# A change to a kernel

A Trainium2 kernel in raw Bass. Each change is traced through the code before it is run; then its result is given, and at the end why.

## The inputs

From the reference program:

~~~python
D_MODEL = 1024
BATCH = 1
SEQ = 256
DEPTH = 1
D_CONV = D_MODEL
CONV_WIDTH = 31
N_HEADS = 8
HEAD_DIM = 64
V_DIM = 2 * HEAD_DIM
ROT_DIM = HEAD_DIM // 4
ROPE_THETA = 500000.0
Q_BLOCK = 128
QK_W = N_HEADS * 2 * HEAD_DIM
V_W = N_HEADS * V_DIM
N_EXPERTS = 32
TOP_K = 4
D_FF = D_MODEL
SWIGLU_ALPHA = 1.702
SWIGLU_LIMIT = 7.0
EPS = 1e-6
IN_COLS = 2 * D_CONV + 2 * QK_W + V_W + 2 * D_MODEL
kernel_name = 'hybrid_conformer_diffattn_moe_block'
_drawn_inputs = setup_inputs
def setup_inputs(seed: int = 0) -> dict:
    key = jax.random.key(seed)
    ks = jax.random.split(key, 32)
    f32 = jnp.float32
    L = DEPTH
    def nrm(k, shape, scale):
        return jax.random.normal(k, shape, f32) * scale
    return {
        'x': nrm(ks[0], (BATCH, SEQ, D_MODEL), 1.0),
        'c': nrm(ks[1], (BATCH, D_MODEL), 1.0),
        'positions': (jnp.arange(SEQ, dtype=jnp.int32)[None, :]
                      + jax.random.randint(ks[2], (BATCH, 1), 0, 1024, dtype=jnp.int32)),
        'w_ada': nrm(ks[3], (L, D_MODEL, 6 * D_MODEL), 0.5 * D_MODEL ** -0.5),
        'b_ada': nrm(ks[4], (L, 6 * D_MODEL), 0.02),
        'norm1_g': 1.0 + nrm(ks[5], (L, D_MODEL), 0.1),
        'w_in': nrm(ks[6], (L, D_MODEL, IN_COLS), D_MODEL ** -0.5),
        'conv_w': nrm(ks[7], (L, CONV_WIDTH, D_CONV), CONV_WIDTH ** -0.5),
        'conv_b': nrm(ks[8], (L, D_CONV), 0.02),
        'conv_ln_g': 1.0 + nrm(ks[9], (L, D_CONV), 0.1),
        'conv_ln_b': nrm(ks[10], (L, D_CONV), 0.02),
        'w_conv_out': nrm(ks[11], (L, D_CONV, D_MODEL), D_CONV ** -0.5),
        'b_conv_out': nrm(ks[12], (L, D_MODEL), 0.02),
        'q_norm_g': 1.0 + nrm(ks[13], (L, HEAD_DIM), 0.1),
        'k_norm_g': 1.0 + nrm(ks[14], (L, HEAD_DIM), 0.1),
        'lambda_q1': nrm(ks[15], (L, HEAD_DIM), 0.1),
        'lambda_k1': nrm(ks[16], (L, HEAD_DIM), 0.1),
        'lambda_q2': nrm(ks[17], (L, HEAD_DIM), 0.1),
        'lambda_k2': nrm(ks[18], (L, HEAD_DIM), 0.1),
        'subln_g': 1.0 + nrm(ks[19], (L, V_DIM), 0.1),
        'w_attn_out': nrm(ks[20], (L, V_W, D_MODEL), V_W ** -0.5),
        'b_gate': nrm(ks[21], (L, 2 * D_MODEL), 0.02),
        'w_o': nrm(ks[22], (L, D_MODEL, D_MODEL), D_MODEL ** -0.5),
        'norm2_g': 1.0 + nrm(ks[23], (L, D_MODEL), 0.1),
        'w_router': nrm(ks[24], (L, D_MODEL, N_EXPERTS), D_MODEL ** -0.5),
        'b_router': nrm(ks[25], (L, N_EXPERTS), 0.01),
        'w_up': nrm(ks[26], (L, N_EXPERTS, D_MODEL, 2 * D_FF), D_MODEL ** -0.5),
        'b_up': nrm(ks[27], (L, N_EXPERTS, 2 * D_FF), 0.02),
        'w_down': nrm(ks[28], (L, N_EXPERTS, D_FF, D_MODEL), D_FF ** -0.5),
        'b_down': nrm(ks[29], (L, N_EXPERTS, D_MODEL), 0.02),
    }
def setup_inputs(seed=0):
    import zlib
    import numpy as np
    out = dict(_drawn_inputs(seed))
    spreads = {}
    factors = {'conv_b': 6.231,
     'conv_ln_g': 3.539,
     'conv_ln_b': 8.0,
     'b_conv_out': 6.887,
     'q_norm_g': 4.637,
     'k_norm_g': 5.349,
     'lambda_q1': 6.327,
     'lambda_k1': 8.0,
     'lambda_q2': 6.476,
     'lambda_k2': 8.0,
     'subln_g': 2.964,
     'b_gate': 8.0,
     'b_router': 4.571,
     'b_up': 8.0,
     'b_down': 8.0}
    for name, (base, spread) in spreads.items():
        noise = np.random.default_rng([zlib.crc32(name.encode()), seed]).standard_normal(out[name].shape)
        drawn = base * np.exp(spread * noise) if base else spread * noise
        out[name] = __import__('jax').numpy.asarray(drawn.astype(out[name].dtype))
    for name, factor in factors.items():
        out[name] = (out[name] * factor).astype(out[name].dtype)
    return out
~~~

## The kernel

This version passes the check below. Parts that the changes do not touch are left out, as marked.

~~~python
import math
from contextlib import ExitStack
import concourse.bass as bass
from concourse import mybir
F32 = mybir.dt.float32
BF16 = mybir.dt.bfloat16
I32 = mybir.dt.int32
U32 = mybir.dt.uint32
ALU = mybir.AluOpType
ACT = mybir.ActivationFunctionType
AX = mybir.AxisListType.X
P = 128
T = 256
TT = T // P
D = 1024
KD = D // P
NB = 512
HEADS = 8
HD = 64
VD = 128
ROT = 16
HALF = ROT // 2
THETA = 500000.0
TAPS = 31
PAD = TAPS - 1
EXPERTS = 32
# ... lines 27 to 32 stand in the diff
PARTS = 5
MEAN_AT, VAR_AT = 2, 4
ALPHA = 1.702
LIMIT = 7.0
LAM_INIT = 0.2
SUBLN = 1.0 - LAM_INIT
BLOCKF = KD * NB
RING = 6
NSLOT = 11
# ... lines 42 to 51 left out
def build(nc, x, c, positions, w_ada, b_ada, norm1_g, w_in, conv_w, conv_b, conv_ln_g, conv_ln_b,
# ... lines 53 to 55 left out
    with ctx:
        def sb(name, shape, dt=F32):
            return ctx.enter_context(nc.sbuf_tensor(name, shape, dt))
        def sem(name):
            return ctx.enter_context(nc.semaphore(name))
# ... lines 61 to 68 left out
        unit_ends = sb("unit_ends", [1, EXPERTS], I32)
# ... lines 70 to 98 left out
        ada_bias = early[:, 0:3 * NB].rearrange("p (g n) -> p g n", g=3)
        convw_rows = early[:, 4 * NB:4 * NB + 2 * P].rearrange("p (a c) -> p a c", a=2)
        norm2_rows = early[0:4, 5 * NB:5 * NB + T]
        col_rows = early[0:64, 6 * NB:6 * NB + P]
        lam_in = early[:, 3200:3456].rearrange("p (i e) -> p i e", i=4)
        qk_g = early[:, 3456:3584].rearrange("p (i e) -> p i e", i=2)
        rot = early[:, 3584:3840].rearrange("p (i g j) -> p i g j", i=4, g=8)
        rope = early[:, 3840:3968].rearrange("p (i t j) -> p i t j", i=8, t=TT)
        qk_sq = early[:, 4 * NB:5 * NB]
        x1T = buf_d
        area_q = buf_d[:, :, :].rearrange("p a b -> p (a b)")
# ... lines 110 to 124 stand in the diff
        lgT_sb = area_k[:, 64:64 + T]
# ... lines 126 to 136 stand in the diff
        gate2 = area_k[:, 1616:1616 + NB]
        xg_scale, xg_shift = (area_k[:, 2128 + KD * i:2128 + KD * i + KD].rearrange("p (g r) -> p r g", r=2) for i in range(2))
        rstd2 = area_k[:, 2144:2144 + TT]
        ebias = late[0:3 * EXPERTS, :].bitcast(BF16)
        ebias_f, ebias_r = (slot(HEAD_SLOT, D * i, D * i + D)[0:3 * EXPERTS, :] for i in range(2))
        modrow2 = late[:, 0:2 * NB].rearrange("p (a n) -> p a n", a=2)
# ... lines 143 to 157 left out
        thr = small([EXPERTS, T // SLOTS])
        above = small([EXPERTS, T // SLOTS])
# ... lines 160 to 189 left out
        iota_e = small([P, UCOLS])
        iota_s = small([P, GROUPS, SLOTS])
# ... lines 192 to 194 left out
        PS = [ctx.enter_context(nc.psum_tensor(f"bank{i}", [P, NB], F32)) for i in range(8)]
        UP, GX, DOWN, TR = PS[0], PS[1], PS[2], PS[3]
        Y = [[PS[4], PS[5]], [PS[6], PS[7]]]
        blk_full = [sem(f"blk_full{i}") for i in range(RING)]
        w_full = [sem(f"w_full{i}") for i in range(NSLOT)]
        chunk_used = [sem(f"chunk{j}_used") for j in range(CHUNKS)]
        in_c, in_x, in_rows, in_cols, in_small, in_bias, in_moe, in_eb, in_rows2 = (
            sem(n) for n in ("in_c", "in_x", "in_rows", "in_cols", "in_small", "in_bias", "in_moe",
                             "in_eb", "in_rows2"))
        made = sem("constants_made")
        zeroed = sem("bias_rows_zeroed")
        c_ready, ada_done, xT_done = (sem(n) for n in ("c_ready", "ada_done", "xT_done"))
        place_ready, ends_ready, warm = sem("place_ready"), sem("ends_ready"), sem("sqrt_table_warm")
        conv_in = [sem(f"conv_rows{i}_in") for i in range(4)]
        row_done, row_kept, col_done, mod1_ready, vec_done, quarter_done, lo_full, lo_free = (
            sem(n) for n in ("row_done", "row_kept", "col_done", "mod1_ready", "vec_done", "quarter_done",
                             "lo_full", "lo_free"))
        xn_ready, h1T_low, h1T_high = (sem(n) for n in ("xn_ready", "h1T_low", "h1T_high"))
        bank_full = [sem(f"bank_full{i}") for i in range(4)]
        bank_free = [sem(f"bank_free{i}") for i in range(4)]
        glu_sig, qk_ready, rope_ready, rope_arg = (sem(n) for n in ("glu_sig", "qk_ready", "rope_ready", "rope_arg"))
        act_step, dve_step, x_ssq = sem("act_step"), sem("dve_step"), sem("x_ssq")
        sc_full, s_max, exp_done, pa_ready, o_ready = (
            sem(n) for n in ("sc_full", "s_max", "exp_done", "pa_ready", "o_ready"))
        on_ready, lam_arg = (
            sem(n) for n in ("on_ready", "lam_arg"))
        conv_done, csq_ready, ln_ready, sw_sig, swish_ready = (
            sem(n) for n in ("conv_done", "csq_ready", "ln_ready", "sw_sig", "swish_ready"))
        gate_ready, mixed, h_sq, h_rms, ws_ready, b2_done, pos0_ready = (
            sem(n) for n in ("gate_ready", "mixed", "h_sq", "h_rms", "ws_ready", "b2_done", "pos0_ready"))
        lg_ready, tw_ready, routed_ready, comb_ready, m_ready, oh_ready, units_ready = (
# ... lines 226 to 233 stand in the diff
        out_left, out_right, stored, u_step = sem("out_left"), sem("out_right"), sem("stored"), sem("u_step")
        def block_of(w, col):
            return w[0, :, col:col + NB].rearrange("(k p) n -> p k n", p=P)
        def ada_block(col, i):
            return w_ada[0, :, col:col + 4 * NB].rearrange("(p k) n -> p k n", k=KD)[:, 2 * i:2 * i + 2, :]
        FIRST_ADA, FIRST_CONV = (0, 2, 3, 5), (1, 4)
# ... lines 240 to 244 left out
        blocks += [ada_block(4 * NB, i) for i in range(4)]
        QK0 = len(blocks)
        blocks += [block_of(w_in, NB * i) for i in range(4, 8)]
        ADA0[1] = len(blocks)
        blocks += [ada_block(8 * NB, i) for i in range(4)]
        V0 = len(blocks)
        blocks += [block_of(w_in, NB * i) for i in range(8, 10)]
        GATE0 = len(blocks)
        blocks += [block_of(w_in, NB * i) for i in range(10, 14)]
        COUT0 = len(blocks)
        blocks += [block_of(w_conv_out, 0), block_of(w_conv_out, NB)]
        AOUT0 = len(blocks)
        blocks += [block_of(w_attn_out, 0), block_of(w_attn_out, NB)]
        WO0 = len(blocks)
        blocks += [block_of(w_o, 0), block_of(w_o, NB)]
# ... lines 260 to 275 left out
        def chunk_slot(e, j):
            return (CHUNKS * e + j) % NSLOT
        def chunk_landed(e, j):
            return 16 * ((CHUNKS * e + j) // NSLOT + 1)
        def wslot(e, j):
            return slot(SLOT_ORDER[chunk_slot(e, j)])
        def up_chunk(e, g):
            return wslot(e, g).rearrange("p (r n) -> p r n", r=2)
        def down_chunk(e, h):
            return wslot(e, 4 + h).rearrange("p (g r n) -> p g r n", g=2, r=2)
        def up_group(flat, g):
            return flat.rearrange("p (h c b q) -> p h b c q", h=2, b=2, q=4)[:, g // 2, g % 2, :, :]
# ... lines 288 to 310 left out
        OT_USE = use_of["oT", 0]
# ... lines 312 to 317 left out
        units_bank, units_full = PS[END_USE % 4], sem("units_full")
# ... lines 319 to 347 left out
            return PS[4 + k] if k < 4 else bank(CONV_USE + k)
        def full(eng, use):
            eng.wait_ge(bank_full[use % 4], use // 4 + 1)
        def freed(eng, use):
            eng.wait_ge(bank_free[use % 4], use // 4 + 1)
# ... lines 353 to 358 stand in the diff
            sp.dma_start(cT[:], c.rearrange("b (p k) -> p (b k)", k=KD)).then_inc(in_c, 16)
            sp.dma_start(x_tok[:], x[0].rearrange("(t p) d -> p t d", p=P)).then_inc(in_x, 16)
            for i in range(4):
                for m in range(2):
                    n, dst, src = first_ada(i, m)
                    sp.dma_start(dst, src).then_inc(blk_full[place(n)], 16)
                for h in range(2):
                    src = w_in[0, T * i:T * i + T, D * h:D * h + NB].rearrange("(k p) n -> p k n", p=P)
                    sp.dma_start(first_conv(i)[:, :, h, :], src).then_inc(conv_in[i], 16)
                if i == 0:
                    sp.wait_ge(zeroed, 1)
                    for m in range(2):
                        rows = b_ada[0, D * m:D * m + D].rearrange("(i j c) -> j i c", i=4, j=2)
                        dst = ada_bias[64 * m:64 * m + 64:32, 0, :].rearrange("j (i c) -> j i c", i=4)
                        sp.dma_start(dst, rows).then_inc(in_rows, 16)
            for n, src in enumerate(blocks):
# ... lines 375 to 377 left out
                dst = blk(n, src.shape[1])
                for half in range(parts_of(n)):
                    pair = parts_of(n) == 2
                    sp.dma_start(dst[:, :, T * half:T * half + T] if pair else dst,
                                 src[:, :, half, :] if pair else src).then_inc(blk_full[place(n)], 16)
            def load_chunk(e, j):
                if j < 4:
                    src = w_up[0, e, 2 * P * j:2 * P * j + 2 * P, :].rearrange("(p r) n -> p (r n)", r=2)
                    dst = wslot(e, j)
                else:
                    src = w_down[0, e, NB * (j - 4):NB * (j - 4) + NB, :].rearrange("(p r) n -> p (r n)", r=4)
                    dst = wslot(e, j)
                sp.dma_start(dst, src).then_inc(w_full[chunk_slot(e, j)], 16)
# ... lines 391 to 411 left out
            for e in range(EXPERTS - 1):
                end = sp.value_load(unit_ends[0:1, e:e + 1], min_val=e + 1, max_val=UCOLS - 1)
                for j in range(CHUNKS):
                    n = CHUNKS * e + j + NSLOT
                    if n < CHUNKS * EXPERTS:
                        sp.wait_ge(chunk_used[j], end)
                        load_chunk(n // CHUNKS, n % CHUNKS)
            for tt in range(TT):
                sp.wait_ge(out_left, tt + 1)
                sp.dma_start(out[0, tt * P:(tt + 1) * P, 0:NB], x_tok[:, tt, 0:NB]).then_inc(stored, 16)
            sp.wait_ge(stored, 16 * 2 * TT)
        @block.gpsimd
        def _(pool):
            g = nc.gpsimd
            n = 0
            def step(ins):
                nonlocal n
                n += 1
                ins.then_inc(made, 1)
                pool.wait_ge(made, n)
# ... lines 432 to 457 left out
            step(g.iota(iota_e[:], pattern=[[1, UCOLS]], base=0, channel_multiplier=0,
                        allow_small_or_imprecise_dtypes=True))
            step(g.iota(iota_s[:], pattern=[[0, GROUPS], [1, SLOTS]], base=0, channel_multiplier=0,
# ... lines 461 to 467 left out
            def parts(dst, src, rest, sem_, n):
                part(g.tensor_copy(dst[0:96, :], src[0:96, :]), sem_, n + 1)
                part(g.tensor_tensor(rest[0:96, :], src[0:96, :], dst[0:96, :], ALU.subtract), sem_, n + 2)
                for q in (1, 2):
                    rows = slice(32 * q, 32 * q + 32)
                    part(g.tensor_copy(dst[rows, :], rest[rows, :]), sem_, n + 2 + q)
                part(g.tensor_tensor(dst[64:96, :], rest[64:96, :], dst[64:96, :], ALU.subtract), sem_, n + PARTS)
# ... lines 475 to 477 left out
            for piece in range(3):
                src = b_up[0, :, D * piece:D * piece + D] if piece < 2 else b_down[0]
                dst = ebias[:, D * piece:D * piece + D]
                for q in range(3):
                    pool.dma_start(ebias_f[32 * q:32 * q + 32, :], src).then_inc(in_eb, 16)
                if piece == 0:
                    pool.wait_ge(swish_ready, KD)
                    for i in range(2):
                        for q in range(4):
                            pool.dma_start(gate1[32 * q:32 * q + 32, NB * i:NB * i + NB],
# ... lines 488 to 491 left out
                    pool.wait_ge(mod_ready, 16 * 12)
                pool.wait_ge(in_eb, 48 * (piece + 1))
                parts(dst, ebias_f, ebias_r, ebias_ready, PARTS * piece)
            pool.wait_ge(h_sq, 4)
            g.tensor_copy(place_s, iota_s).then_inc(place_ready, 1)
# ... lines 497 to 502 stand in the diff
            s = nc.scalar
            def load(dst, src, into):
                act_e.dma_start(dst, src).then_inc(into, 16)
            act_e.wait_ge(in_c, 16)
            s.activation(c_sig[:], cT[:], ACT.Sigmoid).then_inc(act_step, 1)
# ... lines 508 to 523 left out
            s.activation(rstd[:, 0:TT], ssq[:, 0:TT], ACT.Sqrt, scale=1.0 / D, bias=eps[:]).then_inc(x_ssq, 1)
            for i in range(4):
                act_e.wait_ge(xT_done, 1 + 2 * (i // 2))
                act_e.wait_ge(mod1_ready, i + 1)
                s.activation(h1T[:, 2 * i, :], PS[2][:, T * (i % 2):T * (i % 2) + T], ACT.Identity,
                             scale=mod1[:, 1, 2 * i:2 * i + 1], bias=mod1[:, 0, 2 * i:2 * i + 1]).then_inc(h1T_low, 1)
            for i, w in enumerate((lambda_q1, lambda_k1, lambda_q2, lambda_k2)):
                load(lam_in[:, i, :], w.to_broadcast([P, HD]), in_small)
            for i, w in enumerate((q_norm_g, k_norm_g)):
                load(qk_g[:, i, :], w.to_broadcast([P, HD]), in_small)
            for tt in range(TT):
                load(pos_i[:, tt:tt + 1], positions[0, tt * P:(tt + 1) * P].rearrange("(p o) -> p o", o=1), in_small)
            def glu_gate(k):
# ... lines 537 to 541 left out
                s.activation(sg_conv[:, k % 4, :], conv_bank(k)[:, T:2 * T], ACT.Sigmoid).then_inc(glu_sig, 1)
            for k in range(5):
                glu_gate(k)
            load(br_b[:], b_router.to_broadcast([P, EXPERTS]), in_bias)
# ... lines 546 to 558 left out
            for i in range(8):
# ... lines 560 to 564 left out
                s.activation(qk_ss[:, 1, :], qk_ss[:, 0, :], ACT.Sqrt, scale=1.0 / HD, bias=eps[:]).then_inc(glu_sig, 1)
            for i in range(4):
                full(act_e, V_USE[i])
                s.copy(v_tok[:, i % 2, NB * (i // 2):NB * (i // 2) + NB], bank(V_USE[i])[:, :]).then_inc(
                    bank_free[V_USE[i] % 4], 1)
            for i in range(8):
                full(act_e, QKT_USE + i)
                dst = (qT if i < 4 else kT)[:, 2 * (i % 4):2 * (i % 4) + 2, :]
                s.copy(dst, bank(QKT_USE + i)[:, :].rearrange("p (h t) -> p h t", h=2)).then_inc(
                    bank_free[(QKT_USE + i) % 4], 1)
            def keep_aT(h):
                use = aT_use(h)
                full(act_e, use)
                s.copy(aT[:], bank(use)[:, 0:384]).then_inc(bank_free[use % 4], 1)
# ... lines 579 to 584 left out
            for h in range(HEADS):
                par = h % 2
                act_e.wait_ge(s_max, h + 1)
                for part in range(2):
                    sc = PS[4 + 2 * par + part]
                    for blk_q, (a, b) in enumerate(((0, P), (P, 3 * P))):
                        at = 2 * blk_q + part
                        s.activation(pr[:, par, part, a:b], sc[:, a:b], ACT.Exp, scale=HD ** -0.5,
                                     bias=smax[:, par, at:at + 1], accum_out=ssum[:, par, at:at + 1]).then_inc(exp_done, 1)
# ... lines 594 to 605 left out
                if h == VAR_AT:
                    full(act_e, VAR_USE)
                    s.activation(ln_std[:], bank(VAR_USE)[:, 0:T], ACT.Sqrt, scale=1.0 / D, bias=eps[:]).then_inc(
                        bank_free[VAR_USE % 4], 1)
                if h == VAR_AT + 1:
                    act_e.wait_ge(ln_ready, 1)
                    for k in range(KD):
                        s.activation(u_conv[:, k, 0:T], conv_acc[:, k, :], ACT.Sigmoid, scale=cols[:, 8 + k:9 + k],
# ... lines 614 to 617 left out
            s.activation(rstd[:], ssq[:], ACT.Sqrt, scale=1.0 / VD, bias=eps[:]).then_inc(o_ready, 1)
            for i in range(2):
                s.activation(gates[:, KD * i:KD * i + KD, :], gates[:, KD * i:KD * i + KD, :], ACT.Sigmoid).then_inc(gate_ready, 1)
            for i in range(4):
                full(act_e, OT_USE + i)
                s.activation(oT[:, 4 * (i % 2):4 * (i % 2) + 4, P * (i // 2):P * (i // 2) + P],
                             bank(OT_USE + i)[:, :].rearrange("p (k t) -> p k t", k=4), ACT.Copy,
                             scale=cols[:, 25:26]).then_inc(bank_free[(OT_USE + i) % 4], 1)
            def square(tt, half):
                freed(act_e, WO_USE + 2 * tt + half)
                if tt or half:
                    act_e.wait_ge(h_sq, 2 * tt + half)
                s.activation(junk, x_tok[:, tt, NB * half:NB * half + NB], ACT.Square,
                             accum_out=h_ss[:, half, tt:tt + 1]).then_inc(h_sq, 1)
            def keep_x1T(i):
                tt, half = i // 2, i % 2
                full(act_e, X1T_USE[i])
                s.copy(x1T[:, 4 * half:4 * half + 4, P * tt:P * tt + P],
# ... lines 636 to 644 left out
            for tt in range(TT):
                s.activation(rstd2[:, tt:tt + 1], h_ss[:, 1, tt:tt + 1], ACT.Sqrt, scale=1.0 / D,
                             bias=h_bias[:, tt:tt + 1]).then_inc(h_rms, 1)
            full(act_e, LGT_USE)
            s.copy(lgT_sb, bank(LGT_USE)[:, 0:T]).then_inc(bank_free[LGT_USE % 4], 1)
            act_e.wait_ge(lg_ready, 1)
            for tt in range(TT):
                s.activation(tw[:, TOPK * tt:TOPK * tt + TOPK], top[:, tt, 0:TOPK], ACT.Exp, bias=top_neg[:, tt:tt + 1],
                             accum_out=tsum[:, tt:tt + 1]).then_inc(tw_ready, 1)
                s.activation(ex[:, tt, :], lg[:, tt, :], ACT.Exp, bias=top_neg[:, tt:tt + 1]).then_inc(tw_ready, 1)
            act_e.wait_ge(gathered, 1)
            s.copy(xg, GX[:, 0:T]).then_inc(xs_ready, 1)
# ... lines 657 to 671 stand in the diff
                act_e.wait_ge(out_right, tt + 1)
                act_e.dma_start(out[0, tt * P:(tt + 1) * P, NB:D], x_tok[:, tt, NB:D]).then_inc(stored, 16)
        @block.vector
        def _(dve):
            v = nc.vector
            n = 0
            def step(ins):
                nonlocal n
                n += 1
                ins.then_inc(dve_step, 1)
                dve.wait_ge(dve_step, n)
# ... lines 683 to 686 left out
            v.tensor_tensor(c_act[:], c_sig[:].unsqueeze(2).to_broadcast([P, KD, 32]),
                            cT[:].unsqueeze(2).to_broadcast([P, KD, 32]), ALU.mult).then_inc(c_ready, 1)
# ... lines 689 to 693 left out
            for i in range(4):
                dve.wait_ge(row_done, i + 1)
                v.tensor_tensor(modrow[:, P * i:P * i + P], PS[0][:, 0:P], ada_bias[:, 0, P * i:P * i + P],
                                ALU.add).then_inc(row_kept, 1)
# ... lines 698 to 701 left out
                at = slice(2 * i, 2 * i + 2)
                step(v.tensor_copy(mod1[:, 0, at], PS[0][:, P:P + 64:32]))
                v.scalar_tensor_tensor(mod1[:, 1, at], PS[0][:, P + 64:2 * P:32], 1.0, cols[:, 32 + 2 * i:34 + 2 * i],
                                       ALU.add, ALU.mult).then_inc(mod1_ready, 1)
                dve.wait_ge(mod1_ready, i + 1)
                dve.wait_ge(xT_done, 2 + 2 * (i // 2))
                v.tensor_scalar(h1T[:, 2 * i + 1, :], PS[3][:, T * (i % 2):T * (i % 2) + T], mod1[:, 1, 2 * i + 1:2 * i + 2],
                                mod1[:, 0, 2 * i + 1:2 * i + 2], ALU.mult, ALU.add).then_inc(h1T_high, 1)
# ... lines 710 to 712 left out
            def ada_row(gi):
# ... lines 714 to 716 left out
                v.tensor_tensor(modrow2[:, gi, :], bank(use)[:, :], ada_bias[:, 1 + gi, :], ALU.add).then_inc(bank_free[use % 4], 1)
# ... lines 718 to 721 left out
            def tap(k, w):
                at = KD * w + k
# ... lines 724 to 791 left out
            for i in range(8):
                use = QK_USE + i
                tt, col, which = i % 2, NB * ((i // 2) % 2), i // 4
                dst = (q_tok, k_tok)[which][:, tt, col:col + NB].rearrange("p (g e) -> p g e", g=8)
                dve.wait_ge(glu_sig, KD + 2 * i + 1)
                v.tensor_reduce(qk_ss[:, 0, :], qk_sq.rearrange("p (g e) -> p g e", g=8), axis=AX,
                                op=ALU.add).then_inc(qk_ready, 1)
                dve.wait_ge(glu_sig, KD + 2 * i + 2)
                step(v.reciprocal(qk_ss[:, 1, :], qk_ss[:, 1, :]))
                v.tensor_tensor(dst, bank(use)[:, :].rearrange("p (g e) -> p g e", g=8),
                                qk_ss[:, 1, :].unsqueeze(2).to_broadcast([P, 8, HD]), ALU.mult).then_inc(bank_free[use % 4], 1)
# ... lines 803 to 812 left out
                v.tensor_tensor(x2, rot[:, 2, :, :], rot[:, 3, :, :], ALU.add).then_inc(qk_ready, 1)
# ... lines 814 to 825 left out
            v.scalar_tensor_tensor(by_chunk[:, 1, :, :, :], columns(1, 0), 1.0, gain, ALU.add, ALU.mult).then_inc(
# ... lines 827 to 840 left out
            for h in range(HEADS):
                par = h % 2
                dve.wait_ge(sc_full, h + 1)
                for blk_q, (a, b) in enumerate(((0, P), (P, 3 * P))):
                    for part in range(2):
                        at = 2 * blk_q + part
# ... lines 847 to 864 left out
                if h == MEAN_AT:
                    full(dve, MEAN_USE)
                    v.scalar_tensor_tensor(conv_acc[:], bank(MEAN_USE)[:, 0:T].unsqueeze(1).to_broadcast([P, KD, T]),
                                           -1.0 / D, conv_acc[:], ALU.mult, ALU.add).then_inc(bank_free[MEAN_USE % 4], 1)
                if h == MEAN_AT - 1:
                    dve.wait_ge(conv_done, KD)
                    v.tensor_reduce(ln_std[:], conv_acc[:].rearrange("p k t -> p t k"), axis=AX,
                                    op=ALU.add).then_inc(conv_sum, 1)
                if h == VAR_AT - 1:
                    dve.wait_ge(csq_ready, 1)
                    v.tensor_reduce(ln_std[:], u_conv[:, :, 0:T].rearrange("p k t -> p t k"), axis=AX,
                                    op=ALU.add).then_inc(conv_sum, 1)
# ... lines 877 to 888 left out
            v.tensor_tensor(o_tok[:].rearrange("p t (h e) -> p (t h) e", h=HEADS),
                            o_tok[:].rearrange("p t (h e) -> p (t h) e", h=HEADS),
                            rstd[:].unsqueeze(2).to_broadcast([P, 16, VD]), ALU.mult).then_inc(on_ready, 1)
# ... lines 892 to 897 left out
            v.tensor_tensor(wr_sum[0:1, :], wr_sum[0:1, :], br_b[0:1, :], ALU.add).then_inc(ws_ready, 1)
            v.tensor_tensor(wr[:], wr[:], mod2[:, 1, :].unsqueeze(2).to_broadcast([P, KD, EXPERTS]), ALU.mult).then_inc(ws_ready, 1)
# ... lines 900 to 908 left out
            for i in range(4):
# ... lines 910 to 915 left out
                v.tensor_tensor(mixT[:, 2 * i:2 * i + 2, :], m, ga, ALU.add).then_inc(mixed, 1)
            dve.wait_ge(mod_ready, 16 * 12)
            def add_branch(tt, half):
# ... lines 919 to 922 left out
                v.tensor_tensor(x_tok[:, tt, cs], x_tok[:, tt, cs], bank(use)[:, :], ALU.add).then_inc(bank_free[use % 4], 1)
# ... lines 924 to 927 left out
            v.tensor_scalar(h_bias[:], h_ss[:, 0, :], 1.0 / D, EPS, ALU.mult, ALU.add).then_inc(h_rms, 1)
# ... lines 929 to 940 left out
            for tt in range(TT):
                ins = v.scalar_tensor_tensor(lg[:, tt, :], bank(LG_USE)[:, EXPERTS * tt:EXPERTS * tt + EXPERTS], rstd2[:, tt:tt + 1],
                                             b2[:], ALU.mult, ALU.add)
# ... lines 944 to 952 left out
            places = (P, TT * TOPK, EXPERTS)
            step(v.tensor_tensor(comb4, iota_e[:, 0:EXPERTS].unsqueeze(1).to_broadcast(places),
                                 topn[:].unsqueeze(2).to_broadcast(places), ALU.is_equal))
# ... lines 956 to 959 left out
            v.tensor_scalar(pos0[:], bank(RK_USE)[:, T + 4:T + 4 + TT], -ROUTED, None, ALU.add).then_inc(pos0_ready, 1)
# ... lines 961 to 965 left out
            ins.then_inc(pick_ready, 1)
            e = slice(0, EXPERTS)
            step(v.tensor_scalar(above[:], thr[:], ecol[e, 0:1], None, ALU.is_lt))
            step(v.tensor_reduce(ecol[e, 1:2], above[:], axis=AX, op=ALU.add))
            v.tensor_copy(m_col[:, 0:1], ecol[e, 1:2]).then_inc(m_ready, 1)
            v.tensor_scalar(rankT, bank(RK_USE)[0:EXPERTS, 0:T], -ROUTED, None, ALU.add).then_inc(bank_free[RK_USE % 4], 1)
# ... lines 972 to 977 left out
            v.tensor_copy(unit_ends[:], bank(END_USE)[0:1, 32:32 + EXPERTS]).then_inc(ends_ready, 1)
            v.tensor_copy(ecol[:, 3:5], bank(END_USE)[0:3 * EXPERTS, 0:2]).then_inc(bank_free[END_USE % 4], 1)
            freed(dve, END_USE)
            dve.wait_ge(ends_ready, 1)
            step(v.tensor_scalar(u_end, iota_e[0:3 * EXPERTS, :], ecol[:, 3:4], None, ALU.is_ge))
# ... lines 983 to 996 stand in the diff
            v.tensor_copy(uwt, b[:, 128:128 + TT * UCOLS].rearrange("p (t u) -> p t u", t=TT)).then_inc(units_ready, 1)
            dve.wait_ge(units_ready, 2)
            def make_pick(u):
                for tt in range(TT):
# ... lines 1001 to 1035 stand in the diff
        @block.tensor
        def _(pe):
            t = nc.tensor
            def wait_block(n):
                pe.wait_ge(blk_full[place(n)], 16 * loads_before[n])
            def ada_rows(use, n0, i):
                wait_block(n0 + i)
                for k in (2 * i, 2 * i + 1):
                    for gi in range(4):
                        ins = t.matmul(bank(use)[32 * gi:32 * gi + 32, :], c_act[:, k, :], blk(n0 + i, 2)[:, k % 2, NB * gi:NB * gi + NB],
# ... lines 1046 to 1066 left out
            def conv_rows(i, tiles):
                for k in tiles:
                    for half in range(2):
                        for kk in range(2):
                            ins = t.matmul(PS[4 + k][:, T * half:T * half + T], first_conv(i)[:, kk, half, P * k:P * k + P],
# ... lines 1072 to 1109 left out
            for k in range(4, KD):
# ... lines 1111 to 1114 left out
                for half in range(2):
                    at = T * half + P * (k % 2)
# ... lines 1117 to 1126 left out
            def channels(use, n, c, j, rhs):
                at = P * (2 * c + j)
# ... lines 1129 to 1191 left out
            for h in range(HEADS):
# ... lines 1193 to 1197 left out
                for blk_q, (a, b) in enumerate(((0, P), (P, 3 * P))):
                    for part in range(2):
                        rows = slice(HD * part, HD * part + HD)
# ... lines 1201 to 1263 left out
            def turn_x1(i):
                use, tt, half = X1T_USE[i], i // 2, i % 2
# ... lines 1266 to 1271 left out
            def seed(tt, i):
                t.matmul(Y[tt][i][:, :], ident[:], x_tok[:, tt, NB * i:NB * i + NB], start=True, stop=True, skip_group_check=True)
# ... lines 1274 to 1280 left out
            for r in range(2):
                for g in range(GROUPS):
# ... lines 1283 to 1306 left out
            def gather():
                for tt in range(TT):
                    for g in range(GROUPS):
                        ins = t.matmul(GX[SLOTS * g:SLOTS * g + SLOTS, 0:T], pick[:, tt, :], x_tok[:, tt, T * g:T * g + T],
                                       start=(tt == 0), stop=(tt == TT - 1))
                ins.then_inc(gathered, 1)
            def transpose_halves(bank_, at, src):
# ... lines 1314 to 1320 stand in the diff
                        ins = t.matmul(Y[tt][i][:, :], Cmb[rows, P * tt:P * tt + P], oe[rows, :], start=False, stop=True,
# ... lines 1322 to 1328 stand in the diff
                return up_group(ebias[:, 0:2 * D], g)
            def down_bias(g):
                return ebias[:, 2 * D + NB * (g // 2):2 * D + NB * (g // 2) + NB]
            e = slice(0, EXPERTS)
            fill(pe, GA_USE)
            pe.wait_ge(pick_ready, 1)
# ... lines 1335 to 1342 left out
            pe.wait_ge(xs_ready, 1)
            transpose_halves(GX, T, xg).then_inc(xt_done, 1)
# ... lines 1345 to 1352 left out
            t.matmul(b[:, 0:TT * UCOLS].rearrange("p (t u) -> p t u", t=TT), down_b[:],
                     ubase.unsqueeze(1).to_broadcast([EXPERTS, TT, UCOLS]), start=True, stop=False)
            for tt in range(TT):
                t.matmul(b[:, UCOLS * tt:UCOLS * tt + UCOLS], rankT[:, P * tt:P * tt + P], onehot_b[e, :], start=False,
                         stop=(tt == TT - 1))
            freed(pe, CT_USE)
            for tt in range(TT):
                ins = t.matmul(b[:, P + UCOLS * tt:P + UCOLS * tt + UCOLS], combT[:, P * tt:P * tt + P], onehot[e, :],
                               start=True, stop=True)
# ... lines 1362 to 1393 stand in the diff
                    pe.wait_ge(w_full[chunk_slot(e, 4 + h)], chunk_landed(e, 4 + h))
                    for g in range(2):
                        at = SLOTS * (2 * h + g)
                        for i in range(2):
                            for r in range(2):
                                rows = slice(SLOTS * (2 * i + r), SLOTS * (2 * i + r) + SLOTS)
# ... lines 1400 to 1415 stand in the diff
def kernel(**inputs):
    import numpy as _np
    import concourse.bacc as _bacc
    from concourse.bass_utils import run_bass_kernel_spmd as _run
    nc = _bacc.Bacc("TRN2", target_bir_lowering=False, num_devices=1)
# ... lines 1421 to 1429 left out
~~~

## The check

Each version is built for the chip and then run in the instruction-level simulator with its race detector on. The run must end, and the outputs must be finite and agree with the reference within bounds. A version can fail by a data race, a semaphore race, a deadlock, NaN or inf, wrong values, a read of memory that it has not written, or a refusal by the build. The simulator fills memory that was never written with NaN and refuses most reads of bytes that still belong to an earlier tile.

## Change 1, to the kernel above

~~~diff
--- before.py
+++ after.py
@@ -27,6 +27,7 @@
 TOPK = 4
 SLOTS = 32
 UCOLS = 64
+QUEUE = 4
 GROUPS = P // SLOTS
 CHUNKS = 6
 EPS = 1e-6
@@ -110,15 +111,15 @@
         area_k = u_conv[:, :, :].rearrange("p a b -> p (a b)")
         Cmb = area_q[:, 0:T]
         xgT = area_q[:, T:2 * T].rearrange("p (r s) -> p r s", r=2)
-        act = area_q[:, 512:768]
-        actT = area_q[:, 768:1024].rearrange("p (r s) -> p r s", r=2)
-        xg = area_q[:, 1024:1280]
+        queue = area_q[:, 512:512 + QUEUE * T]
+        actT = area_q[:, 1792:2048].rearrange("p (r s) -> p r s", r=2)
+        xg = area_q[:, 1536:1792]
         combT = area_q[0:EXPERTS, 512:512 + T]
         rankT = area_q[0:EXPERTS, 768:768 + T // 2].bitcast(BF16)
         ubase = area_q[0:EXPERTS, 896:896 + UCOLS // 2].bitcast(BF16)
         onehot_b = area_q[0:3 * EXPERTS, 928:928 + UCOLS // 2].bitcast(BF16)
         u_end = area_q[0:3 * EXPERTS, 960:960 + UCOLS]
-        oe = area_q[:, 1536:2048]
+        oe = area_k[:, 848:848 + NB]
         pick = area_k[:, 0:TT * SLOTS].rearrange("p (t s) -> p t s", t=TT)
         pickw = area_k[:, 64:64 + TT * P].rearrange("p (t s) -> p t s", t=TT)
         junk = area_k[:, 64:64 + NB]
@@ -126,11 +127,11 @@
         lg = area_k[:, 320:384].rearrange("p (t e) -> p t e", t=TT)
         onehot = area_k[0:3 * EXPERTS, 384:384 + UCOLS]
         place_s = area_k[:, 448:448 + P].rearrange("p (g s) -> p g s", g=GROUPS)
-        sel = area_k[0:3 * EXPERTS, 576:576 + SLOTS // 2].bitcast(BF16)
+        sel_up = area_k[0:3 * EXPERTS, 576:576 + SLOTS // 2].bitcast(BF16)
+        sel_down = area_k[0:3 * EXPERTS, 2146:2146 + SLOTS // 2].bitcast(BF16)
         glu = area_k[:, 592:848]
         comb4 = glu.rearrange("p (k e) -> p k e", e=EXPERTS)
-        lin = area_k[:, 848:1104]
-        sg = area_k[:, 1104:1360]
+        act = glu
         upos = area_k[:, 1360:1488].rearrange("p (t u) -> p t u", t=TT)
         uwt = area_k[:, 1488:1616].rearrange("p (t u) -> p t u", t=TT)
         gate1 = area_k[:, 592:592 + D]
@@ -226,8 +227,11 @@
             sem(n) for n in ("lg_ready", "tw_ready", "routed_ready", "comb_ready", "m_ready",
                              "oh_ready", "units_ready"))
         mod_ready, ebias_ready, conv_sum = (sem(n) for n in ("mod_ready", "ebias_ready", "conv_sum"))
-        pick_ready, pickw_ready, sel_ready, gathered, xs_ready, xt_done, xm_ready, cmb_ready = (
-            sem(n) for n in ("pick_ready", "pickw_ready", "sel_ready", "gathered", "xs_ready", "xt_done", "xm_ready", "cmb_ready"))
+        pick_ready, pickw_ready, gathered, xs_ready, xt_done, xm_low, xm_ready, cmb_ready = (
+            sem(n) for n in ("pick_ready", "pickw_ready", "gathered", "xs_ready", "xt_done", "xm_low", "xm_ready", "cmb_ready"))
+        sel_up_ready, sel_down_ready, raw_ready, glu_read, cmb_read = (
+            sem(n) for n in ("sel_up_ready", "sel_down_ready", "raw_ready", "glu_read", "cmb_read"))
+        act_kept = sem("act_kept")
         glu_ready, sg_ready, act_ready, t_done, actT_ready, oe_ready, combined = (
             sem(n) for n in ("glu_ready", "sg_ready", "act_ready", "t_done", "actT_ready", "oe_ready", "combined"))
         UP_DONE, DOWN_DONE = chunk_used[3], chunk_used[5]
@@ -353,6 +357,15 @@
         def fill(pe, use):
             if use >= 4:
                 pe.wait_ge(bank_free[use % 4], use // 4)
+        up_pairs = UP[:, :].rearrange("p (f two) -> p f two", two=2)
+        def expert_end(eng, e):
+            return eng.value_load(unit_ends[0:1, e:e + 1], min_val=e + 1, max_val=UCOLS - 1)
+        def run_end(first, end):
+            n = (end - first).with_bounds(min_val=1, max_val=T // SLOTS)
+            more = ((n - 1) >> 2).with_bounds(min_val=0, max_val=1)
+            return (first + (n - more * (n - QUEUE)).with_bounds(min_val=1, max_val=QUEUE)).with_bounds(min_val=1, max_val=UCOLS - 1)
+        def queued(u, first):
+            return queue[:, bass.ds((u - first).with_bounds(min_val=0, max_val=QUEUE - 1) * T, T)]
         block = ctx.enter_context(nc.Block())
         @block.sync
         def _(sp):
@@ -497,6 +510,8 @@
             pool.wait_ge(bank_full[LGT_USE % 4], LGT_USE // 4 + 1)
             g.memset(Cmb, 0.0).then_inc(cmb_ready, 1)
             g.memset(oe, 0.0).then_inc(oe_ready, 1)
+            g.memset(queue[:, 3 * T:3 * T + 1], 0.0).then_inc(glu_ready, 1)
+            g.memset(queue[:, 3 * T + 1:3 * T + 2], 0.0).then_inc(raw_ready, 1)
         MADE = 1 + 1 + 1 + 1 + 2 + 1 + 2 * TT + 2 + 3 + 2 + (1 + 2) + 1 + 1 + HALF + 1
         @block.scalar
         def _(act_e):
@@ -657,15 +672,30 @@
             full(act_e, CT_USE)
             s.copy(combT, bank(CT_USE)[0:EXPERTS, 0:T]).then_inc(bank_free[CT_USE % 4], 1)
             act_e.wait_ge(ends_ready, 1)
-            count = act_e.value_load(unit_ends[0:1, EXPERTS - 1:EXPERTS], min_val=EXPERTS, max_val=UCOLS - 1)
-            with act_e.Fori(0, count) as u:
-                act_e.wait_ge(glu_ready, u + 1)
-                s.activation(sg, glu, ACT.Sigmoid, scale=ALPHA).then_inc(sg_ready, 1)
+            def up_part(u, first):
                 act_e.wait_ge(gathered, u + 2)
                 s.copy(xg, GX[:, 0:T]).then_inc(xs_ready, 1)
+                act_e.wait_ge(UP_DONE, u + 1)
+                s.copy(queued(u, first), up_pairs[:, :, 1]).then_inc(raw_ready, 1)
+                act_e.wait_ge(glu_read, u + 1)
+                s.activation(glu, glu, ACT.Sigmoid, scale=ALPHA).then_inc(sg_ready, 1)
+            def down_part(u, first):
+                act_e.wait_ge(act_ready, u + 1)
+                s.copy(act, queued(u, first)).then_inc(act_kept, 1)
                 act_e.wait_ge(t_done, u + 1)
                 s.copy(actT, TR[:, 0:T].rearrange("p (r s) -> p r s", r=2)).then_inc(actT_ready, 1)
+                act_e.wait_ge(cmb_read, u + 1)
                 s.copy(Cmb, TR[:, T:2 * T]).then_inc(cmb_ready, 1)
+            begin = 0
+            for e in range(EXPERTS):
+                end = expert_end(act_e, e)
+                with act_e.Fori(begin, end, QUEUE) as first:
+                    last = run_end(first, end)
+                    with act_e.Fori(first, last) as u:
+                        up_part(u, first)
+                    with act_e.Fori(first, last) as u:
+                        down_part(u, first)
+                begin = end
             for tt in range(TT):
                 act_e.wait_ge(combined, 2 * tt + 2)
                 s.copy(x_tok[:, tt, NB:D], Y[tt][1][:, :]).then_inc(out_right, 1)
@@ -983,14 +1013,18 @@
             step(v.scalar_tensor_tensor(onehot, iota_e[0:3 * EXPERTS, :], ecol[:, 4:5], u_end, ALU.is_ge, ALU.subtract))
             v.tensor_copy(onehot_b, onehot).then_inc(oh_ready, 1)
             v.scalar_tensor_tensor(ubase, iota_e[e, :], ecol[e, 4:5], onehot[e, :], ALU.subtract, ALU.mult).then_inc(oh_ready, 1)
-            v.tensor_copy(sel, onehot[:, 0:1].to_broadcast([3 * EXPERTS, SLOTS])).then_inc(sel_ready, 1)
-            def apply_mod(link, at, done):
-                seen = GX[:, T:2 * T].rearrange("p (r g s) -> p r g s", r=2, g=GROUPS)
-                to = xgT.rearrange("p r (g s) -> p r g s", g=GROUPS)
-                link(v.tensor_tensor(to, seen, xg_scale.unsqueeze(3).to_broadcast([P, 2, GROUPS, SLOTS]), ALU.mult), at)
-                v.tensor_tensor(to, to, xg_shift.unsqueeze(3).to_broadcast([P, 2, GROUPS, SLOTS]), ALU.add).then_inc(done, 1)
+            v.tensor_copy(sel_up, onehot[:, 0:1].to_broadcast([3 * EXPERTS, SLOTS])).then_inc(sel_up_ready, 1)
+            v.tensor_copy(sel_down, onehot[:, 0:1].to_broadcast([3 * EXPERTS, SLOTS])).then_inc(sel_down_ready, 1)
+            def apply_mod(link, at, half, done):
+                pair = slice(2 * half, 2 * half + 2)
+                seen = GX[:, T:2 * T].rearrange("p (r g s) -> p r g s", r=2, g=GROUPS)[:, :, pair, :]
+                to = xgT.rearrange("p r (g s) -> p r g s", g=GROUPS)[:, :, pair, :]
+                places = [P, 2, 2, SLOTS]
+                link(v.tensor_tensor(to, seen, xg_scale[:, :, pair].unsqueeze(3).to_broadcast(places), ALU.mult), at)
+                v.tensor_tensor(to, to, xg_shift[:, :, pair].unsqueeze(3).to_broadcast(places), ALU.add).then_inc(done, 1)
             dve.wait_ge(xt_done, 1)
-            apply_mod(lambda ins, at: step(ins), 0, xm_ready)
+            apply_mod(lambda ins, at: step(ins), 0, 0, xm_low)
+            apply_mod(lambda ins, at: step(ins), 0, 1, xm_ready)
             dve.wait_ge(units_full, 1)
             b = units_bank
             v.tensor_copy(upos, b[:, 0:TT * UCOLS].rearrange("p (t u) -> p t u", t=TT)).then_inc(units_ready, 1)
@@ -1001,35 +1035,51 @@
                     ins = v.tensor_scalar(pick[:, tt, :], place_s[:, 0, :], upos[:, tt, bass.ds(u, 1)], rstd2[:, tt:tt + 1],
                                           ALU.is_equal, ALU.mult)
                 ins.then_inc(pick_ready, 1)
-            def make_sel(u):
-                v.tensor_copy(sel, onehot[:, bass.ds(u, 1)].to_broadcast([3 * EXPERTS, SLOTS])).then_inc(sel_ready, 1)
-            count = dve.value_load(unit_ends[0:1, EXPERTS - 1:EXPERTS], min_val=EXPERTS, max_val=UCOLS - 1)
-            PER_UNIT = 3
-            with dve.Fori(0, count) as u:
-                def link(ins, k):
-                    ins.then_inc(u_step, 1)
-                    dve.wait_ge(u_step, u * PER_UNIT + k)
-                dve.wait_ge(xt_done, u + 1)
+            def make_sel(dst, u, ready):
+                v.tensor_copy(dst, onehot[:, bass.ds(u, 1)].to_broadcast([3 * EXPERTS, SLOTS])).then_inc(ready, 1)
+            def make_pickw(u):
                 for tt in range(TT):
                     ins = v.tensor_scalar(pickw[:, tt, :], place_s.rearrange("p a s -> p (a s)"),
                                           upos[:, tt, bass.ds(u, 1)], uwt[:, tt, bass.ds(u, 1)],
                                           ALU.is_equal, ALU.mult)
                 ins.then_inc(pickw_ready, 1)
+            make_pickw(0)
+            PER_UNIT = 3
+            def up_part(u, first):
+                def link(ins, k):
+                    ins.then_inc(u_step, 1)
+                    dve.wait_ge(u_step, u * PER_UNIT + k)
+                lin = queued(u, first)
                 make_pick(u + 1)
+                dve.wait_ge(xt_done, u + 2)
+                dve.wait_ge(chunk_used[1], u + 1)
+                apply_mod(link, 1, 0, xm_low)
                 dve.wait_ge(UP_DONE, u + 1)
-                pairs = UP[:, :].rearrange("p (f two) -> p f two", two=2)
-                v.tensor_scalar(glu, pairs[:, :, 0], LIMIT, None, ALU.min).then_inc(glu_ready, 1)
-                link(v.tensor_scalar(lin, pairs[:, :, 1], LIMIT, -LIMIT, ALU.min, ALU.max), 1)
-                dve.wait_ge(glu_ready, u + 1)
-                link(v.scalar_tensor_tensor(lin, lin, 1.0, glu, ALU.add, ALU.mult), 2)
+                v.tensor_scalar(glu, up_pairs[:, :, 0], LIMIT, None, ALU.min).then_inc(glu_ready, 1)
+                apply_mod(link, 2, 1, xm_ready)
+                dve.wait_ge(raw_ready, u + 2)
+                link(v.tensor_scalar(lin, lin, LIMIT, -LIMIT, ALU.min, ALU.max), 3)
+                dve.wait_ge(glu_ready, u + 2)
+                v.scalar_tensor_tensor(lin, lin, 1.0, glu, ALU.add, ALU.mult).then_inc(glu_read, 1)
+                make_sel(sel_up, u + 1, sel_up_ready)
                 dve.wait_ge(sg_ready, u + 1)
-                v.tensor_tensor(act, lin, sg, ALU.mult).then_inc(act_ready, 1)
-                dve.wait_ge(gathered, u + 2)
-                make_sel(u + 1)
-                dve.wait_ge(xt_done, u + 2)
-                apply_mod(link, 3, xm_ready)
+                v.tensor_tensor(lin, lin, glu, ALU.mult).then_inc(act_ready, 1)
+            def down_part(u):
+                dve.wait_ge(t_done, u + 1)
+                make_pickw(u + 1)
                 dve.wait_ge(DOWN_DONE, u + 1)
                 v.tensor_tensor(oe, DOWN[:, :], gate2, ALU.mult).then_inc(oe_ready, 1)
+                make_sel(sel_down, u + 1, sel_down_ready)
+            begin = 0
+            for e in range(EXPERTS):
+                end = expert_end(dve, e)
+                with dve.Fori(begin, end, QUEUE) as first:
+                    last = run_end(first, end)
+                    with dve.Fori(first, last) as u:
+                        up_part(u, first)
+                    with dve.Fori(first, last) as u:
+                        down_part(u)
+                begin = end
             for tt in range(TT):
                 dve.wait_ge(combined, 2 * tt + 1)
                 v.tensor_copy(x_tok[:, tt, 0:NB], Y[tt][0][:, :]).then_inc(out_left, 1)
@@ -1314,7 +1364,7 @@
                 for r in range(2):
                     ins = t.transpose(bank_[:, at + P * r:at + P * r + P], src.rearrange("p (c r) -> p r c", r=2)[:, r, :], ident[:])
                 return ins
-            def combine(done=None):
+            def combine(read=None, done=None):
                 for tt in range(TT):
                     for i in range(2):
                         rows = slice(P // 2 * i, P // 2 * i + P // 2)
@@ -1322,7 +1372,9 @@
                                        skip_group_check=True)
                         if done is not None:
                             ins.then_inc(done, 1)
-            def bias_rows(bank_, groups, rows):
+                if read is not None:
+                    ins.then_inc(read, 1)
+            def bias_rows(bank_, groups, sel, rows):
                 for g in groups:
                     t.matmul(bank_[SLOTS * g:SLOTS * g + SLOTS, :], sel, rows(g), start=True, stop=False)
             def up_bias(g):
@@ -1362,32 +1414,40 @@
             ins.then_inc(units_full, 1)
             pe.wait_ge(ebias_ready, 3 * PARTS)
             pe.wait_ge(ends_ready, 1)
-            def unit(e, u):
+            def up_rows(e, j):
+                w = up_chunk(e, j)
+                pe.wait_ge(w_full[chunk_slot(e, j)], chunk_landed(e, j))
+                for r in range(2):
+                    for g in range(GROUPS):
+                        ins = t.matmul(UP[SLOTS * g:SLOTS * g + SLOTS, :], xgT[:, r, SLOTS * j:SLOTS * j + SLOTS],
+                                       up_group(w[:, r, :], g), start=False, stop=(j == 3 and r == 1))
+                ins.then_inc(chunk_used[j], 1)
+            def up_part(e, u):
+                pe.wait_ge(xm_low, u + 1)
+                pe.wait_ge(sel_up_ready, u + 1)
+                pe.wait_ge(glu_ready, u + 1)
+                pe.wait_ge(raw_ready, u + 1)
+                bias_rows(UP, range(GROUPS), sel_up, up_bias)
+                up_rows(e, 0)
+                up_rows(e, 1)
                 pe.wait_ge(xm_ready, u + 1)
-                pe.wait_ge(sel_ready, u + 1)
-                bias_rows(UP, range(GROUPS), up_bias)
-                for j in range(4):
-                    w = up_chunk(e, j)
-                    pe.wait_ge(w_full[chunk_slot(e, j)], chunk_landed(e, j))
-                    for r in range(2):
-                        for g in range(GROUPS):
-                            ins = t.matmul(UP[SLOTS * g:SLOTS * g + SLOTS, :], xgT[:, r, SLOTS * j:SLOTS * j + SLOTS],
-                                           up_group(w[:, r, :], g), start=False, stop=(j == 3 and r == 1))
-                    ins.then_inc(chunk_used[j], 1)
-                pe.wait_ge(oe_ready, u + 1)
-                pe.wait_ge(cmb_ready, u + 1)
-                combine()
-                pe.wait_ge(units_ready, 2)
-                bias_rows(DOWN, (0, 2), down_bias)
                 pe.wait_ge(pick_ready, u + 2)
                 gather()
+                up_rows(e, 2)
+                pe.wait_ge(xs_ready, u + 2)
+                transpose_halves(GX, T, xg).then_inc(xt_done, 1)
+                up_rows(e, 3)
+            def down_part(e, u):
                 pe.wait_ge(pickw_ready, u + 1)
+                pe.wait_ge(cmb_ready, u + 1)
                 for tt in range(TT):
                     t.transpose(TR[:, T + P * tt:T + P * tt + P], pickw[:, tt, :], ident[:])
-                pe.wait_ge(act_ready, u + 1)
+                pe.wait_ge(act_kept, u + 1)
                 transpose_halves(TR, 0, act).then_inc(t_done, 1)
-                pe.wait_ge(xs_ready, u + 2)
-                transpose_halves(GX, T, xg).then_inc(xt_done, 1)
+                pe.wait_ge(oe_ready, u + 1)
+                combine(read=cmb_read)
+                pe.wait_ge(sel_down_ready, u + 1)
+                bias_rows(DOWN, (0, 2), sel_down, down_bias)
                 pe.wait_ge(actT_ready, u + 1)
                 for h in range(2):
                     w = down_chunk(e, h)
@@ -1400,16 +1460,21 @@
                                 ins = t.matmul(DOWN[rows, :], actT[:, r, at:at + SLOTS], w[:, g, r, NB * i:NB * i + NB],
                                                start=(r == 1 and h == 0 and g == 0), stop=(h == 1 and g == 1))
                     ins.then_inc(chunk_used[4 + h], 1)
+            pe.wait_ge(units_ready, 2)
             begin = 0
             for e in range(EXPERTS):
-                end = pe.value_load(unit_ends[0:1, e:e + 1], min_val=e + 1, max_val=UCOLS - 1)
-                with pe.Fori(begin, end) as u:
-                    unit(e, u)
+                end = expert_end(pe, e)
+                with pe.Fori(begin, end, QUEUE) as first:
+                    last = run_end(first, end)
+                    with pe.Fori(first, last) as u:
+                        up_part(e, u)
+                    with pe.Fori(first, last) as u:
+                        down_part(e, u)
                 begin = end
             pe.wait_ge(xm_ready, begin + 1)
             pe.wait_ge(cmb_ready, begin + 1)
             pe.wait_ge(oe_ready, begin + 1)
-            combine(combined)
+            combine(done=combined)
 _INS = ['x', 'c', 'positions', 'w_ada', 'b_ada', 'norm1_g', 'w_in', 'conv_w', 'conv_b', 'conv_ln_g', 'conv_ln_b',
         'w_conv_out', 'b_conv_out', 'q_norm_g', 'k_norm_g', 'lambda_q1', 'lambda_k1', 'lambda_q2', 'lambda_k2',
         'subln_g', 'w_attn_out', 'b_gate', 'w_o', 'norm2_g', 'w_router', 'b_router', 'w_up', 'b_up', 'w_down', 'b_down']
~~~

### Trace

1. The hunks, in order.
 - `QUEUE = 4` is added.
 - In `area_q`, `queue` takes 512:1536, `xg` 1536:1792 and `actT` 1792:2048.
 - In `area_k`, `oe` takes 848:1360, `sel` splits into `sel_up` (576:592) and `sel_down` (2146:2162), `act = glu`, and `lin` and `sg` vanish.
 - New semaphores: `xm_low`, `sel_up_ready`, `sel_down_ready`, `raw_ready`, `glu_read`, `cmb_read`, `act_kept`.
 - Helpers `up_pairs`, `expert_end`, `run_end` and `queued` are added.
 - Pool gains two one-column memsets with increments.
 - ScalarE, VectorE and TensorE loops become per-expert runs of up to four up parts, then as many down parts.
 - `apply_mod` works in halves, and `combine` can signal `cmb_read`.

2. Loop bounds. An expert has at most T//SLOTS = 8 units. For n=1, `more`=0 and the run is 1. For n=4, (3>>2)=0 gives 4. For n=5, (4>>2)=1 gives 5-(5-4)=4, then the second trip has n=1. For n=8, 7>>2=1 gives 4, then 4. All three engines use the same formula, so their trips agree. `u - first` stays 0..3, and the queue offset reaches at most 768+256=1024, the queue's width. `u + 1` is at most 63, inside UCOLS=64. `more * (n - QUEUE)` multiplies two runtime values; whether the builder accepts it is not shown.

3. Does the queue overwrite live routing operands? It covers `combT`, `rankT`, `ubase`, `onehot_b` and `u_end`. The first ScalarE write to slot 0 follows `act_e.wait_ge(UP_DONE, u + 1)`. TensorE issues the units matmuls, which read the first four, before the first up part, and the Trainium skill (TensorE page) says matmuls complete in program order. `u_end` is read by VectorE before `onehot` exists, and TensorE needs `onehot`. Closed for slots 0 and 1. Slots 2 and 3 fall on old x1T bytes, read for the logits before LGT was full.

4. Pool memsets write area_q columns 1280 and 1281, in slot 3. They follow the LGT wait. Their increments make `glu_ready` and `raw_ready` 1, TensorE waits both at u=0, and ScalarE's first slot-3 write comes after UP_DONE. VectorE's first `glu_ready` increment and ScalarE's first `raw_ready` increment also follow UP_DONE≥1, so no other increment can meet the first waits.

5. `oe` moves onto the former `lin`/`sg`, also inside `gate1` (592:1616). Pool clears it after LGT full. The gate1 products feed `x_tok`, the x1 transposes and then the logits, so its readers are ahead. `act`, at 592:848, does not meet 848:1360. `sel_down` starts just after `rstd2` (2144:2146); the declaration giving the width of `u_conv` is left out, but eight rows of T+PAD=286 would make 2288.

6. Up part, u=0. TensorE passes `xm_low`≥1, `sel_up_ready`≥1, `glu_ready`≥1 and `raw_ready`≥1, and runs chunks 0 and 1. It passes `xm_ready`≥1 and `pick_ready`≥2 (VectorE's `make_pick(1)` comes first in its part), and gathers. `gathered`=2 lets ScalarE write `xg`, `xs_ready`=2 follows, the transpose gives `xt_done`=2, and chunk 3 gives UP_DONE=1. VectorE waits `xt_done`≥2 and `chunk_used[1]`≥1 before overwriting xgT groups 0 and 1, which only chunks 0 and 1 read. Groups 2 and 3 are overwritten after UP_DONE. No cycle appears.

7. Could the next gather hit GX while VectorE reads it? Up part u+1 waits `xm_ready`≥u+2 before gathering, which covers both halves. ScalarE's GX read ends before `xs_ready`, ahead of the transposes into the same bank. `pick` is rewritten only after VectorE has waited for `xt_done`, which follows the gather that read it.

8. Activation chain. VectorE writes `glu` (`glu_ready`=u+2). ScalarE writes the raw odd half to the queue (`raw_ready`=u+2). `link` values are 3u+1, 3u+2, 3u+3, matching PER_UNIT=3. The clamp waits raw_ready, and the product waits the link and glu_ready, then raises `glu_read`. ScalarE takes the sigmoid in place only after `glu_read`≥u+1, and VectorE multiplies after `sg_ready`≥u+1. Since sg_ready follows glu_read, the first product has completed. The value is clamp(lin)+1 times glu times sigmoid, as before.

9. UP is read by two engines after the same UP_DONE: ScalarE takes `up_pairs[:, :, 1]` and VectorE `up_pairs[:, :, 0]`. No wait separates these reads, and both engines are likely to be parked there. The Trainium skill (PSUM page) says such read pairs on one bank collide on silicon. The bytes are disjoint and neither access writes. TensorE's next write to UP waits for both `glu_ready` and `raw_ready`, so every write/read pair is ordered. Whether the simulator's detector counts read against read is not shown; this stays open as the main risk.

10. Down part, u=0, first run of two units. ScalarE waits `act_ready`≥1 and copies slot 0 into `act` (= glu). But VectorE may still be in up part 1, using glu? ScalarE enters down parts only after its own up part 1, whose sigmoid is done, yet VectorE's multiply for u=1 still reads glu, and `act_ready`≥1 was met by unit 0.

11. Does any line close step 10? ScalarE after the u=1 sigmoid raises `sg_ready`=2. VectorE then runs `v.tensor_tensor(lin, lin, glu, ALU.mult)`, reading glu, and raises `act_ready`=2. ScalarE's next instructions are `act_e.wait_ge(act_ready, u + 1)` with u=first=0, already true at 1, and `s.copy(act, queued(u, first))`, writing glu. No wait on `act_ready`≥2 lies between. With a one-unit run the wait is exact; with two to four units it is short by up to three. This is an unordered write against a read of area_k 592:848 between ScalarE and VectorE.

12. Is such a run met? With 256 tokens and TOPK=4 there are 1024 assignments over 32 experts, a mean of 32 per expert against SLOTS=32. About half the experts should exceed 32 and take two units. So the race arises in many runs. In time, both engines leave `sg_ready` together and the copy can overwrite glu while it is being multiplied.

13. Remaining places. `pickw` is rewritten after `t_done`≥u+1, `Cmb` after `cmb_read`≥u+1, and `oe` after DOWN_DONE≥u+1. TR is rewritten after `cmb_ready`≥u+1, behind the actT copy too. `act` within the down loop is covered by `t_done`. Weight slots wait `chunk_used[j]`≥end, so repeated runs keep them. The final combine waits begin+1. No deadlock is found.

14. Ranking. The glu overwrite of steps 10 to 12 comes from printed lines and is unordered for every expert with at least two units in a run. The double read of UP also points to a bank conflict, of the same class. Wrong values could follow the overwrite, but a race detector should meet the unordered pair first. The forecast is a data race.

Verdict before the run: it fails with a data race (chance of passing: 8 in 100).

### Result

The version failed with a data race.

~~~text
PsumBankConflict: PSUM bank conflict (core 0): Activation READ(bank0) and the earlier DVE READ(bank0) both use PSUM bank 0, partitions 0-31, and nothing orders them: the earlier instruction is DVE instruction #586 and engine Activation is only synchronized with DVE instructions through #583.
Prior Instruction I-5468 : DVE TensorScalarPtr wait:S[chunk3_used]>=R[DVE_tmp_5457] out=[dt.float32@u_conv_set+592:[[2288, 128], [1, 256]]] in=[dt.float32@bank0_set:[[512, 128], [2, 256]], 7] op0=AluOpType.min reverse0=False op1=AluOpType.bypass reverse1=False apply_transpose=False is_tensor_scalar_addr=False is_scalar_tensor_tensor=False is_tensor_tensor_scan=False negate_second_output=False  update:S[glu_ready]++1
Current Instruction I-1260 : ACT TensorCopy out=[dt.float32@buf_d_set:R[Activation_tmp_1269][[2048, 128], [1, 256]]] in=[dt.float32@bank0_set+1:[[512, 128], [2, 256]]]  update:S[raw_ready]++1
~~~

## Trying a fix

Step 9 found this: DVE #586, the `glu` clamp after `chunk3_used`, and ScalarE's raw copy I-1260 both read bank0, UP; ScalarE knows DVE only through #583. ScalarE must wait for `glu_ready` at `u + 2`. Steps 10 and 11 name a second race, mended by awaiting `last`.

~~~diff
--- before.py
+++ after.py
@@ -677,4 +677,5 @@
                 s.copy(xg, GX[:, 0:T]).then_inc(xs_ready, 1)
                 act_e.wait_ge(UP_DONE, u + 1)
+                act_e.wait_ge(glu_ready, u + 2)
                 s.copy(queued(u, first), up_pairs[:, :, 1]).then_inc(raw_ready, 1)
                 act_e.wait_ge(glu_read, u + 1)
@@ -694,4 +695,5 @@
                     with act_e.Fori(first, last) as u:
                         up_part(u, first)
+                    act_e.wait_ge(act_ready, last)
                     with act_e.Fori(first, last) as u:
                         down_part(u, first)
~~~

`glu_ready` reaches u+2 only when VectorE's UP read has completed, and that read needs nothing from the raw copy, so no cycle arises. `act_ready` reaches `last` after the run's final multiply and before any down part, so `glu` is free. The remaining risk is a fault hidden by the first message, in left-out overlays of `area_k` or `area_q`, or in how the builder lowers `last` as a wait value. Chance of passing: 82 in 100.

The patched version ran through, but was refused by a rule of the check.

~~~text
negative_wait: it waits on a semaphore against a negative constant, or a register that may be negative, for which a chip waits for ever: leave such a wait out: ['Activation_tmp_1302', 'Activation_tmp_1400', 'Activation_tmp_1498', 'Activation_tmp_1596', 'Activation_tmp_1694', 'Activation_tmp_1792', 'Activation_tmp_1890', 'Activation_tmp_1988', 'Activation_tmp
loaded_wait: it waits on a semaphore against a value that is loaded from memory and that nothing bounds; a chip waits for ever on a negative one: load it with value_load(min_val=, max_val=), which asserts them, or wait against max(value, 0): ['Activation_tmp_1302', 'Activation_tmp_1400', 'Activation_tmp_1498', 'Activation_tmp_1596', 'Activation_tmp_1694', 'Activation_tmp_1792', 'Activation_tmp_1890', 'Activation_tmp_1988', 'Activation_tmp
~~~

### A second try, on top of the first

The first try's cause stands: the run went through with no conflict reported, but the patch's form was refused. The printed registers are all Activation's, from 1302 in steps of 98, thus one per expert, which fits the added `act_e.wait_ge(act_ready, last)`, the only new wait outside the unit loops. `last` comes from `run_end`: a loaded `end`, subtractions, a shift and `more * (n - QUEUE)`. The `with_bounds` calls evidently do not satisfy the check, which finds the register possibly negative and unbounded. The list is cut, so later names are unseen. The repair needs the same order from an accepted operand. Waiting for `act_ready` at `u + 1` after each sigmoid in ScalarE's `up_part` does it: the last iteration waits for `last`. `down_part` already uses that operand.

~~~diff
--- before.py
+++ after.py
@@ -681,4 +681,5 @@
                 act_e.wait_ge(glu_read, u + 1)
                 s.activation(glu, glu, ACT.Sigmoid, scale=ALPHA).then_inc(sg_ready, 1)
+                act_e.wait_ge(act_ready, u + 1)
             def down_part(u, first):
                 act_e.wait_ge(act_ready, u + 1)
@@ -695,5 +696,4 @@
                     with act_e.Fori(first, last) as u:
                         up_part(u, first)
-                    act_e.wait_ge(act_ready, last)
                     with act_e.Fori(first, last) as u:
                         down_part(u, first)
~~~

VectorE's multiply needs only `sg_ready`, which ScalarE has just raised, so the new wait cannot close a cycle. At the run's end all its multiplies are counted, and `glu` may be overwritten. The UP read stays behind `glu_ready`. The patched version already ran through, and operands of the form `u + 1` drew no visible complaint. What remains is a refusal hidden in the cut list. Chance of passing: 91 in 100.

The patched version passed the check.

The pass confirms both added orders together. The patch cures the bank fault and was not run on a chip. It gives up the overlap of the two UP reads, and also holds ScalarE's next `xg` copy behind each multiply, though only the run's last needs it. ScalarE's waits for `UP_DONE` in `up_part` and for `act_ready` in `down_part` are now implied and could go.

## Why change 1 failed

The deciding rule comes from the Trainium skill's PSUM page and from the first message: two engines may not use one bank and quadrant at once, reads against reads included, and disjoint columns do not help. Before the change VectorE alone read UP, in both halves, and ScalarE read `glu` from SBUF.

The race of steps 10 and 11 has the plain rule of a reused buffer: its overwriter waits for the last reader of the whole run. Before the change `act` and `glu` were separate, and VectorE wrote both.

The second refusal has its own rule: a wait's operand must be provably not negative, since a chip waits for ever on a negative one.

A chip would be harmed whenever the UP reads overlap, which a shared release makes likely (not run): the page measured `PSUM_COLLISION`, status 1004 and mostly wrong data for ScalarE-read with VectorE-read.

The trace in hindsight. Step 9 held the reported pair but left it "open"; steps 10 to 12 led the forecast with another race. That one, `s.copy(act, queued(u, first))` against the last `v.tensor_tensor(lin, lin, glu, ALU.mult)`, is real by the printed code, though no run reported it. In the patched version each up part ends with `act_e.wait_ge(act_ready, u + 1)`, which orders it.

False: step 12, "both engines leave `sg_ready` together": ScalarE raises it and only VectorE waits on it. Step 14 puts the `glu` overwrite ahead of the bank pair, but the bank pair needs no run of two units and is what the message reports.

The result settles that the detector counts read against read. The 2288-element row in the message confirms step 5's guess. Step 2's doubt is settled too: the builder takes `more * (n - QUEUE)`, and the value serves as a loop bound, but not as a wait's operand. Step 12's share of experts was an estimate.

To carry over. When a change gives a second engine its own read of a PSUM bank in the same 32-partition quadrant, check for a wait between the two readers, even with disjoint columns and no write. One shared producer wait orders neither.
